# A change to a kernel

A Trainium2 kernel in raw Bass. Each change is traced through the code before it is run; then its result is given, and at the end why.

## The inputs

From the reference program:

~~~python
D_MODEL = 1024
BATCH = 1
SEQ = 512
DEPTH = 1
EPS = 1e-6
SGU_CHUNK = 128
SGU_GROUPS = 8
SGU_WIDTH = D_MODEL
SGU_GROUP_DIM = SGU_WIDTH // SGU_GROUPS
GLA_HEADS = 4
GLA_DK = D_MODEL // 2
GLA_DV = D_MODEL
GLA_HEAD_DK = GLA_DK // GLA_HEADS
GLA_HEAD_DV = GLA_DV // GLA_HEADS
GLA_LOWRANK = 16
GLA_GATE_NORMALIZER = 16.0
GLA_CHUNK = 64
D_FF = -(-(8 * D_MODEL) // (3 * 256)) * 256
IN_SIZES = (SGU_WIDTH, SGU_WIDTH, GLA_DK, GLA_DK, GLA_DV, GLA_DV, GLA_LOWRANK, D_MODEL, D_MODEL)
IN_COLS = 2 * SGU_WIDTH + 2 * GLA_DK + 2 * GLA_DV + GLA_LOWRANK + 2 * D_MODEL
kernel_name = "hybrid_gmlp_gla_gated_merge"
_drawn_inputs = setup_inputs
def setup_inputs(seed: int = 0) -> dict:
    key = jax.random.key(seed)
    ks = jax.random.split(key, 24)
    L = DEPTH
    nrm = jax.random.normal
    def dense(k, fan_in, fan_out):
        return nrm(k, (L, fan_in, fan_out), jnp.float32) * fan_in ** -0.5
    def gain(k, d):
        return 1.0 + 0.05 * nrm(k, (L, d), jnp.float32)
    return {
        "x": nrm(ks[0], (BATCH, SEQ, D_MODEL), jnp.float32),
        "norm1_w": gain(ks[1], D_MODEL),
        "w_in": dense(ks[2], D_MODEL, IN_COLS),
        "b_in": 0.02 * nrm(ks[3], (L, IN_COLS), jnp.float32),
        "sgu_ln_w": gain(ks[4], SGU_WIDTH),
        "sgu_ln_b": 0.02 * nrm(ks[5], (L, SGU_WIDTH), jnp.float32),
        "sgu_w": 0.5 * SGU_CHUNK ** -0.5 * nrm(ks[6], (L, SGU_GROUPS, SGU_CHUNK, SGU_CHUNK), jnp.float32),
        "sgu_b": 1.0 + 0.1 * nrm(ks[7], (L, SGU_GROUPS, SGU_CHUNK), jnp.float32),
        "w_gk2": dense(ks[8], GLA_LOWRANK, GLA_DK),
        "b_gk": 0.1 * nrm(ks[9], (L, GLA_DK), jnp.float32),
        "gla_norm_w": gain(ks[10], GLA_HEAD_DV),
        "w_branch_a": dense(ks[11], SGU_WIDTH, D_MODEL),
        "w_branch_b": dense(ks[12], GLA_DV, D_MODEL),
        "w_out": dense(ks[13], D_MODEL, D_MODEL),
        "norm2_w": gain(ks[14], D_MODEL),
        "w_ffn_gate": dense(ks[15], D_MODEL, D_FF),
        "w_ffn_up": dense(ks[16], D_MODEL, D_FF),
        "w_ffn_down": dense(ks[17], D_FF, D_MODEL),
        "final_norm_w": 1.0 + 0.05 * nrm(ks[18], (D_MODEL,), jnp.float32),
    }
def setup_inputs(seed=0):
    import zlib
    import numpy as np
    out = dict(_drawn_inputs(seed))
    spreads = {}
    factors = {'b_in': 3.514,
     'sgu_ln_w': 8.0,
     'sgu_ln_b': 38.011,
     'b_gk': 4.032,
     'gla_norm_w': 3.379,
     'sgu_b': 2.785,
     'norm2_w': 2.834}
    for name, (base, spread) in spreads.items():
        noise = np.random.default_rng([zlib.crc32(name.encode()), seed]).standard_normal(out[name].shape)
        drawn = base * np.exp(spread * noise) if base else spread * noise
        out[name] = __import__('jax').numpy.asarray(drawn.astype(out[name].dtype))
    for name, factor in factors.items():
        out[name] = (out[name] * factor).astype(out[name].dtype)
    return out
~~~

## The kernel

This version passes the check below. Parts that the changes do not touch are left out, as marked.

~~~python
from contextlib import ExitStack
import numpy as np
import concourse.bass as bass
from concourse import mybir
ALU = mybir.AluOpType
ACT = mybir.ActivationFunctionType
F32 = mybir.dt.float32
F32R = mybir.dt.float32r
BF16 = mybir.dt.bfloat16
U8 = mybir.dt.uint8
P = 128
SEQ = 512
# ... lines 13 to 40 left out
DOWN_PAIRS = 2 * DOWN_CHUNKS
# ... lines 42 to 48 left out
BRANCH_PAIRS = 4
MERGE_PAIRS = GATE_PAIRS + BRANCH_PAIRS
LAST_FFN = MERGE_PAIRS + PAIRS
LAST_PAIR = LAST_FFN + DOWN_PAIRS
SKIPPED_MERGE = 2 * MERGE_PAIRS
W_DOWN = B_DOWN + SKIPPED_MERGE + 2 * PAIRS
SKIPPED = SKIPPED_MERGE + 2 * PAIRS + 2 * DOWN_PAIRS
MERGE_LOADS = ((MERGE_PAIRS + 1) // 2 * 16, MERGE_PAIRS // 2 * 16)
N_FORMED, N_HIGH, N_LOW = 11, 12, 9
A_FORMED, A_HIGH, A_LOW, A_REFILL, A_STORED = N_FORMED + 4, N_HIGH + 4, N_LOW + 4, 6, 64
K_QK, K_LR, K_R, K_U, K_GA, K_GB, K_BGK, K_GN, K_N1, K_N2, K_END = 0, 8, 9, 17, 25, 33, 41, 45, 47, 55, 63
# ... lines 60 to 66 stand in the diff
def build(nc, x, x_t, wstream, w_lr, cols, vbias, lnw, lnb, sgub, sgu_wt, w_gk2, ident_d, causal_d, finalw, out):
    with ExitStack() as ctx:
        def sb(name, kb, shape, dtype=F32):
            return nc.alloc_sbuf_tensor_at(name, shape, dtype, offset=BASE + int(kb * KB))
        def sem(name):
            return ctx.enter_context(nc.semaphore(name))
        def at(p, k, o=0):
            i, c = p
            return c * k + o if i is None else i * (2 * k) + (c * k + o)
        raw = [sb(f"raw{s}", 8 * s, [P, BLK]) for s in range(2)]
        w_hi = [sb(f"w_hi{s}", 16 + 8 * s, [P, BLK], F32R) for s in range(2)]
# ... lines 78 to 89 left out
        mcq = sb("mcq", 104, [P, 4, 2, HT])
        mp1 = sb("mp1", 176, [P, 2 * HT])
        mu2 = sb("mu2", 178, [P, 2 * HT])
        h = sb("h", 80, [P, TT, D])
        hn = sb("hn", 96, [P, 2, D])
        cq = sb("cq", 96, [P, 4, 2, HT])
# ... lines 96 to 98 left out
        u2 = sb("u2", 110, [P, 2 * HT])
        u3 = sb("u3", 205, [P, 2 * HT])
# ... lines 101 to 116 left out
        dq = [sb(f"dq{n}", kb, [P, 4, 2, HT]) for n, kb in enumerate((96, 112))]
# ... lines 118 to 126 left out
        SLOT = {"A11": 181, "S1": 189, "A22": 189, "S2": 197, "S4": 197, "S3": 32, "A12": 40}
# ... lines 128 to 185 left out
        down_sums = nc.dram_tensor("down_sums", (4 * DOWN_CHUNKS, P, 4 * HT), F32).ap()
        turned_sums = nc.dram_tensor("turned_sums", (4, P, 4 * HT), F32).ap()
        acc = ctx.enter_context(nc.psum_tensor("acc", [P, 8, HALF], F32))
        bank = [acc[:, b, :] for b in range(8)]
        chain = acc[:, 4:6, :].rearrange("p a (k n) -> p a k n", k=4)
        diff = acc[:, 6:8, :].rearrange("p a (k n) -> p a k n", k=4)
        row_chain = acc[:, 4:6, :].rearrange("p a (k n) -> p (a k) n", k=2)
        row_diff = acc[:, 6:8, :].rearrange("p a (k n) -> p (a k) n", k=2)
        def high_sums(banks):
            return acc[:, banks, 0:HT]
        def low_sums(banks):
# ... lines 197 to 203 stand in the diff
        xt_landed = [None] + [sem(f"xt_landed{q}") for q in range(1, 4)]
        first_half_hi, block0_low = sem("first_half_hi"), sem("block0_low")
        ffn_landed = [sem(f"ffn_landed{s}") for s in range(2)]
        quarter_landed = [sem(f"quarter_landed{hf}") for hf in range(2)]
        x0_landed = [sem(f"x0_landed{k}") for k in range(2)]
        xw_hi_ready, xw_ready = sem("xw_hi_ready"), sem("xw_ready")
        rms_stored, row_landed, xw_scaled = sem("rms_stored"), sem("row_landed"), sem("xw_scaled")
        h_landed, fw_landed, lr_landed = sem("h_landed"), sem("fw_landed"), sem("lr_landed")
        par_landed, ident_landed, gk2_landed = sem("par_landed"), sem("ident_landed"), sem("gk2_landed")
        vbias_landed, ln_landed = sem("vbias_landed"), sem("ln_landed")
        sgub_landed, swt_landed, causal_landed = sem("sgub_landed"), sem("swt_landed"), sem("causal_landed")
# ... lines 215 to 224 left out
        tile_done, tile_free = sem("tile_done"), sem("tile_free")
# ... lines 226 to 242 left out
        gate_done, up_done, sil_ready, act_ready = sem("gate_done"), sem("up_done"), sem("sil_ready"), sem("act_ready")
# ... lines 244 to 250 left out
        product_done, taken, joined = sem("product_done"), sem("taken"), sem("joined")
# ... lines 252 to 257 left out
        part_joined = sem("part_joined")
# ... lines 259 to 270 left out
        def _(sp):
# ... lines 272 to 348 left out
            for p in range(MERGE_PAIRS + 3, LAST_PAIR + 1):
# ... lines 350 to 361 left out
            pair_read((None, LAST_PAIR - 1))
# ... lines 363 to 379 left out
        def _(pool):
# ... lines 381 to 405 left out
            def a22_low(c, high, rows=False):
                plain("A22", c, high, rows)
            def weighted(p):
                u, sg = (p - GATE_PAIRS - 1) % 2, (sg_a, sg_b)[(p - GATE_PAIRS - 1) // 2]
                pool.wait_ge(gates_taken, 4 * GATE_PAIRS)
                pool.wait_ge(tile_free, 4 + 28)
                pool.wait_ge(joined, 5 * p)
                pool.wait_ge(taken, 2 * p)
                for g in range(2):
                    ts = slice(4 * u + 2 * g, 4 * u + 2 * g + 2)
                    half_tiles = sg[:, ts, :].rearrange("p a (h t) -> p (a h) t", h=2)
                    pool.tensor_tensor(half_tiles, mcq[:, :, g, :], half_tiles, ALU.mult).then_inc(branch_taken, 1)
# ... lines 418 to 442 left out
            def gated_pair(p):
                q = (p[0], p[1] - MERGE_PAIRS)
                pool.wait_ge(silp_ready, at(q, 1))
                pool.tensor_tensor(act[:, bass.ds(at(q, 2), 2), :].rearrange("p a (h t) -> p (a h) t", h=2),
                                   silp[:, :, :], cq[:, :, 1, :], ALU.mult).then_inc(pair_ready, 1)
# ... lines 448 to 455 left out
            def add_pair(p, halves=(0, 1)):
                pool.wait_ge(joined, 5 * p)
                pool.wait_ge(taken, 2 * p)
                n = (p - LAST_FFN - 1) % 2
                for i in halves:
                    c0 = n * HALF + i * HT
                    quarter = h[:, :, c0:c0 + HT]
                    pool.tensor_tensor(quarter, quarter, dq[(p - LAST_FFN - 1) % 2][:, 2 * i:2 * i + 2, :, :].rearrange("p j t c -> p (j t) c"),
                                       ALU.add).then_inc(h_added, 1)
# ... lines 465 to 474 left out
            def down_pair(p):
# ... lines 476 to 486 left out
                elif p < LAST_PAIR:
# ... lines 488 to 527 left out
            for p in range(LAST_FFN + 1, LAST_PAIR + 1):
                down_pair(p)
            pool.wait_ge(product_done, 7 * LAST_PAIR - 3)
            low(B_DOWN, 0, 8 * B_DOWN)
            add_pair(LAST_PAIR - 1, (1,))
            pool.wait_ge(product_done, 7 * LAST_PAIR - 2)
            low(B_DOWN + 1, 1, 8 * B_DOWN)
            add_pair(LAST_PAIR)
            low(N_BLKS - 1, 0, 16 * (N_BLKS // 2))
        @block.scalar
        def _(a):
# ... lines 539 to 623 left out
            def queries_or_keys(i):
                for j in range(2):
                    for t in range(2):
                        n = 2 * j + t
                        a.wait_ge(tile_done, i * 4 + (n + 1))
                        a.activation(qk[:, i * 4 + n, :], bank[n][:, :], ACT.Identity,
                                     bias=par[:, i * 4 + (K_QK + n):i * 4 + (K_QK + n) + 1]).then_inc(tile_free, 1)
# ... lines 631 to 647 left out
            with a.Fori(0, HEADS) as i:
                def silu_r(t):
                    a.wait_ge(tile_done, i * 4 + (8 + t + 1))
                    a.activation(yb[:, bass.ds(i * 2 + t, 1), :], bank[t][:, :].unsqueeze(1), ACT.Silu,
                                 bias=par[:, bass.ds(i * 2 + (K_R + t), 1)]).then_inc(tile_free, 1)
# ... lines 653 to 664 left out
                a.activation(ya[:, bass.ds(i * 2, 1), :], bank[0][:, :].unsqueeze(1), ACT.Gelu_apprx_tanh,
                             bias=par[:, bass.ds(i * 2 + K_U, 1)]).then_inc(tile_free, 1)
# ... lines 667 to 669 left out
                a.activation(ya[:, bass.ds(i * 2 + 1, 1), :], bank[1][:, :].unsqueeze(1), ACT.Gelu_apprx_tanh,
                             bias=par[:, bass.ds(i * 2 + (K_U + 1), 1)]).then_inc(tile_free, 1)
# ... lines 672 to 684 left out
            def a21_copy(c, landed, rows=False, u2=None):
                a.wait_ge(k1_landed[c], landed)
                if u2 is not None:
                    a.wait_ge(joined, u2)
# ... lines 689 to 696 left out
            def a22_high(c, n, rows=False):
                plain_high("A22", c, k2_landed, n, rows)
            def s_high(name, src, formed, rows=False):
                a.wait_ge(s_formed, formed)
                if rows:
                    src = row_diff if name == "S3" else row_chain
                a.activation(high_of(name, rows), src, ACT.Copy).then_inc(op_high, 1)
            def gate_tile(n):
# ... lines 705 to 707 left out
                a.activation(sg[:, t, :], bank[n][:, :], ACT.Sigmoid, bias=par[:, kc + t:kc + t + 1]).then_inc(tile_free, 1)
# ... lines 709 to 713 left out
            s_high("S1", chain, 1)
            gate_tile(2)
            s_high("S2", chain, 2)
            s_high("S3", diff, 3)
# ... lines 718 to 720 left out
            def gates_of(p):
                a.wait_ge(joined, 5 * p)
# ... lines 723 to 725 left out
                for g, (sg, kc) in enumerate(((sg_a, K_GA), (sg_b, K_GB))):
                    for half in range(2):
                        t = 2 * p + half
                        a.activation(sg[:, t, :].rearrange("p (h t) -> p h t", h=2), mcq[:, 2 * half:2 * half + 2, g, :], ACT.Sigmoid,
                                     bias=par[:, kc + t:kc + t + 1]).then_inc(gates_taken, 1)
            def merge_p1(p):
                a.wait_ge(product_done, 7 * p - 6)
                if p > 1:
                    a.wait_ge(joined, 5 * p - 9)
                a.activation(mp1[:, :], bank[0][:, :], ACT.Copy).then_inc(taken, 1)
            def merge_c11(p):
# ... lines 737 to 743 left out
                a.activation(mcq[:, 0, :, :], bank[0][:, :].rearrange("p (g t) -> p g t", g=2), ACT.Copy).then_inc(taken, 1)
            def refill(p, product, y, ks, ts):
                a.wait_ge(product_done, 7 * p + product - 7)
# ... lines 747 to 763 left out
            def merge_pair(p):
# ... lines 765 to 784 left out
                s_high("S4", chain, 4 * p)
                if p < MERGE_PAIRS:
                    a.wait_ge(s_low, 3 if p == 1 else 4 * p - 3)
                    a21_copy(1 - c, nn, u2=5 * p - 4)
# ... lines 789 to 803 left out
                if p < MERGE_PAIRS:
                    a.wait_ge(product_done, 7 * p - 1)
                    s_high("S1", chain, 4 * p + 1)
                    s_high("S3", diff, 4 * p + 2)
# ... lines 808 to 814 left out
            a.wait_ge(joined, 5 * MERGE_PAIRS)
# ... lines 816 to 860 left out
            s_high("S1", chain, 4 * MERGE_PAIRS + 1)
# ... lines 862 to 867 left out
            s_high("S3", diff, 4 * MERGE_PAIRS + 3)
            a12_high(0, MERGE_LOADS[0] + 16)
            t_split(3, xt_hi[:, 0:4, HT:SEQ])
            def pair_silu(p):
                a.wait_ge(joined, at(p, 5))
                a.wait_ge(taken, at(p, 2))
                a.activation(silp[:, :, :], cq[:, :, 0, :], ACT.Silu).then_inc(silp_ready, 1)
            def take_p1(p, first=False):
                a.wait_ge(product_done, at(p, 7, 1 - 7))
                if not first:
                    a.wait_ge(joined, at(p, 5, 1 - 10))
                a.activation(p1[:, :], bank[0][:, :], ACT.Copy).then_inc(taken, 1)
            def take_c11(p, first=False):
# ... lines 881 to 883 left out
                a.activation(cq[:, 0, :, :], bank[0][:, :].rearrange("p (g t) -> p g t", g=2), ACT.Copy).then_inc(taken, 1)
            def act_high(m, s):
                a.activation(ah[s][:, :, :], act[:, K_PLAIN + 2 * m:K_PLAIN + 2 * m + 2, :], ACT.Copy).then_inc(ah_ready, 1)
            def pair(p, c, n, nn, first=False, renewed=None, q=None):
# ... lines 888 to 900 left out
                s_high("S4", chain, at(p, 4))
# ... lines 902 to 912 left out
                s_high("S1", chain, at(p, 4, 1), rows)
                s_high("S3", diff, at(p, 4, 2), rows)
# ... lines 915 to 925 left out
            def act_x(p, product, m, ks, ts):
                a.wait_ge(product_done, 7 * p + product - 7)
# ... lines 928 to 934 left out
            def down_c11(p):
# ... lines 936 to 942 left out
                a.activation(dq[(p - LAST_FFN - 1) % 2][:, 0, :, :], bank[0][:, :].rearrange("p (g t) -> p g t", g=2), ACT.Copy).then_inc(taken, 1)
            def down_pair(p):
                c, m = p % 2, (p - LAST_FFN - 1) // 2
                n, nn = loads(p), loads(p + 1)
                ends, last = p == LAST_FFN + 2, p == LAST_PAIR
# ... lines 948 to 962 left out
                s_high("S4", chain, 4 * p, True)
                if last:
                    act_high(1, 1)
                    a.wait_ge(plain_low, 3 * LAST_PAIR)
                    down_high(B_DOWN, 0, s_formed, 4 * LAST_PAIR)
                    down_high(B_DOWN + 1, 1, s_formed, 4 * LAST_PAIR)
# ... lines 969 to 979 left out
                if not last:
                    a.wait_ge(product_done, 7 * p - 1)
                    s_high("S1", chain, 4 * p + 1, True)
                    s_high("S3", diff, 4 * p + 2, True)
# ... lines 984 to 988 left out
            a.wait_ge(act_ready, 2)
# ... lines 990 to 992 left out
            for p in range(LAST_FFN + 1, LAST_PAIR + 1):
                down_pair(p)
            a.wait_ge(joined, 5 * LAST_PAIR)
# ... lines 996 to 1015 left out
        def _(v):
# ... lines 1017 to 1055 left out
            def values(i):
                for t in range(TT):
                    for hf in range(2):
                        v.wait_ge(acc_done, i * 8 + (2 * t + hf + 1))
                        cs = slice(hf * HALF, (hf + 1) * HALF)
                        v.scalar_tensor_tensor(vgs[:, i, t, cs], bank[2 * t + hf][:, :], rstd[:, t:t + 1],
                                               vbias_bc[:, i, cs], ALU.mult, ALU.add).then_inc(acc_free, 1)
# ... lines 1063 to 1082 left out
            x21, x22 = xw[:, 4:8, 0:HT], xw[:, 4:8, HT:SEQ]
# ... lines 1084 to 1086 left out
            v.tensor_tensor(tx[1][:, :, :], x22, tx[0][:, :, :], ALU.subtract).then_inc(t_formed, 1)
            v.tensor_tensor(tx[2][:, :, :], x22, x12, ALU.subtract).then_inc(t_formed, 1)
# ... lines 1089 to 1095 left out
            v.scalar_tensor_tensor(glr[c1, :], bank[4][c1, :], par[c1, K_LR:K_LR + 1], glr[c1, :],
                                   ALU.add, ALU.subtract).then_inc(glr_ready, 1)
# ... lines 1098 to 1113 left out
            for hd in range(HEADS):
                v.wait_ge(zabs_ready, hd + 1)
                v.tensor_scalar(g[:, hd, :], bank[4 + hd][:, :], par[:, K_BGK + hd:K_BGK + hd + 1], 0.0,
                                ALU.add, ALU.min).then_inc(zmin_ready, 1)
# ... lines 1118 to 1125 left out
            def shift_values():
                for t in range(TT):
                    v.wait_ge(vscaled, t + 1)
                    v.tensor_tensor(vgs[:, 1, t, :], vgs[:, 1, t, :], lnb_bc[:, :], ALU.add).then_inc(vn_ready, 2)
            def sums(i):
                v.tensor_tensor_scan(cum[:, :, :].rearrange("p c t -> p (c t)"), keep[:, :],
                                     g[:, bass.ds(i, 1), :].rearrange("p a t -> p (a t)"), 0.0,
                                     ALU.mult, ALU.add).then_inc(cum_ready, 1)
# ... lines 1134 to 1138 left out
            for i in range(HEADS):
                v.wait_ge(exp_ready, i * 3 + 1)
                v.wait_ge(tile_free, 4 + 8)
# ... lines 1142 to 1166 left out
                for n in range(TT - 1):
# ... lines 1168 to 1171 left out
                    else:
                        v.wait_ge(state_ready, i * 3 + n)
                        v.scalar_tensor_tensor(state[:, n, :], state[:, n - 1, :], pair_decay[:, n:n + 1], kv,
                                               ALU.mult, ALU.add).then_inc(state_ready, 1)
                def bias_mixed(q):
                    v.wait_ge(mixed_done, i * 2 + (q + 1))
                    m = bank[4 - q][:, :].rearrange("p (n t) -> p n t", n=TT)
                    v.tensor_tensor(m, m, sgub_bc[:, bass.ds(i * 2 + q, 1), :].broadcast_to([P, TT, P]), ALU.add
                                    ).then_inc(mixed_biased, 1)
                def gate_mixed(q):
                    v.wait_ge(mixed_biased, i * 2 + (q + 1))
                    v.wait_ge(tile_free, i * 4 + (4 + 8 + 3 + q))
# ... lines 1184 to 1186 left out
                v.tensor_tensor(bank[5][:, :], bank[5][:, :], rs[:, :], ALU.add).then_inc(osq_ready, 1)
# ... lines 1188 to 1206 left out
            def form_s1(c, landed, copied, rows=False):
# ... lines 1208 to 1210 left out
                v.tensor_tensor(ch, df, weights_of("A22", c, rows), ALU.add).then_inc(s_formed, 1)
# ... lines 1212 to 1220 left out
            def s_low_of(name, src, high, rows=False):
                v.wait_ge(op_high, high)
                if rows:
                    src = row_diff if name == "S3" else row_chain
# ... lines 1225 to 1229 left out
            s_low_of("S1", chain, 2)
# ... lines 1231 to 1236 left out
            s_low_of("S3", diff, 4)
# ... lines 1238 to 1265 left out
                lo = mt_lo[n][:, :, :] if n < 3 else xt_lo[:, 0:4, HT:SEQ]
                v.wait_ge(t_high, 4 * m + 4 + n + 1)
                v.tensor_tensor(lo, src, hi, ALU.subtract).then_inc(t_low, 1)
            def join_wide(dst, banks, other, joins):
                v.tensor_tensor(dst, low_sums(banks), other, ALU.add).then_inc(part_joined, 1)
                v.wait_ge(part_joined, joins)
                return v.tensor_tensor(dst, high_sums(banks), dst, ALU.add)
            def merge_u2(p):
                v.wait_ge(product_done, 7 * p - 4)
                v.wait_ge(taken, 2 * p - 1)
                join_wide(halves_of(mu2), SECOND_SUM, halves_of(mp1), JOINS * p + (1 - JOINS)).then_inc(joined, 1)
# ... lines 1277 to 1283 stand in the diff
            def merge_c22(p):
                if 2 <= p <= GATE_PAIRS + 1:
                    v.wait_ge(gates_taken, 4 * (p - 1))
# ... lines 1287 to 1299 stand in the diff
                v.tensor_tensor(sg_a[:, ts, :], sg_a[:, ts, :], sg_b[:, ts, :], ALU.add).then_inc(msum_ready, 1)
            def low_out():
                v.wait_ge(hi_ready, B_OUT + 1)
                v.wait_ge(product_done, 7 * MERGE_PAIRS - 3)
                v.tensor_tensor(w_lo[0][:, :], raw_out[0][:, :], w_hi[0][:, :], ALU.subtract).then_inc(lo_ready, 1)
            def merged_low(u):
                v.wait_ge(mg_hi_ready, u + 1)
                if u == 2:
                    v.wait_ge(lo_ready, B_OUT + 2)
                ts = slice(2 * u, 2 * u + 2)
                v.tensor_tensor(mg_lo[:, ts, :], sg_a[:, ts, :], mg_hi[:, ts, :], ALU.subtract).then_inc(mg_ready, 1)
            def merge_pair(p):
# ... lines 1312 to 1314 left out
                if p == 6:
                    merge_c12(5)
                    form_s2(c)
                    s_low_of("S3", diff, 7 * p - 4)
# ... lines 1319 to 1336 left out
                s_low_of("S4", chain, 7 * p)
# ... lines 1338 to 1359 left out
                if not last:
                    s_low_of("S1", chain, 7 * p + 2)
                    if p != 5:
                        s_low_of("S3", diff, 7 * p + 3)
# ... lines 1364 to 1371 left out
            def residual(t, n0):
                for hf in range(2):
                    v.wait_ge(acc_done, n0 + 2 * t + hf + 1)
                    hs = h[:, t, hf * HALF:(hf + 1) * HALF]
                    v.tensor_tensor(hs, bank[2 * t + hf][:, :], hs, ALU.add).then_inc(acc_free, 1)
# ... lines 1377 to 1406 left out
            s_low_of("S1", chain, 7 * MERGE_PAIRS + 2)
            v.wait_ge(s_low, 4 * MERGE_PAIRS + 1)
            form_s2(0)
            def first_gated(t):
                v.wait_ge(sil_ready, t + 1)
                v.wait_ge(up_done, t + 1)
                v.tensor_tensor(act[:, t, :], bank[2 + t][:, :], sil[:, t, :], ALU.mult).then_inc(act_ready, 1)
# ... lines 1414 to 1420 left out
            form_s4(0)
            ffn_t_low(2, tb_lo[2][:, :, :], tb_hi[2][:, :, :])
            s_low_of("S3", diff, 7 * MERGE_PAIRS + 4)
            v.wait_ge(t_formed, N_FORMED + 2)
            v.tensor_tensor(tf[3][:, :, :], b21, tf[1][:, :, :], ALU.subtract).then_inc(t_formed, 1)
            ffn_t_low(3, xt_lo[:, 0:4, HT:SEQ], xt_hi[:, 0:4, HT:SEQ])
            def join_u2(p, first=False):
                v.wait_ge(product_done, at(p, 7, 3 - 7))
                v.wait_ge(taken, at(p, 2, -1))
                if first:
# ... lines 1431 to 1440 stand in the diff
            def join_c22(p, first=False):
# ... lines 1442 to 1454 stand in the diff
                                ).then_inc(al_ready, 1)
            def act_sums(q):
                m = (q - FIRST_SUMS) // 2
                x11, x12, x21, x22 = act_quarters(m)
                t1, t2, t3, t4 = (act_sum[k][:, :, :] for k in SUM_TILES[m])
                if q == FIRST_SUMS:
                    v.wait_ge(pair_ready, 3)
                    v.tensor_tensor(t1, x12, x11, ALU.subtract).then_inc(t_formed, 1)
                    v.wait_ge(t_formed, A_FORMED + 1)
                    v.tensor_tensor(t2, x22, t1, ALU.subtract).then_inc(t_formed, 1)
                if q == FIRST_SUMS + 1:
                    v.wait_ge(t_formed, A_FORMED + 2)
                    v.wait_ge(t_stored, A_STORED + 32)
                    v.tensor_tensor(t3, x22, x12, ALU.subtract).then_inc(t_formed, 1)
                    v.tensor_tensor(t4, x21, t2, ALU.subtract).then_inc(t_formed, 1)
                if q == FIRST_SUMS + 2:
                    v.wait_ge(pair_ready, 7)
                    v.wait_ge(t_stored, A_STORED + 64)
                    v.tensor_tensor(t1, x12, x11, ALU.subtract).then_inc(t_formed, 1)
                    v.tensor_tensor(t3, x22, x12, ALU.subtract).then_inc(t_formed, 1)
                if q == FIRST_SUMS + 3:
                    v.wait_ge(t_formed, A_FORMED + 5)
                    v.wait_ge(t_stored, A_STORED + 64 + 32)
                    v.tensor_tensor(t2, x22, t1, ALU.subtract).then_inc(t_formed, 1)
                    v.wait_ge(t_formed, A_FORMED + 7)
                    v.tensor_tensor(t4, x21, t2, ALU.subtract).then_inc(t_formed, 1)
            def act_t_low_of(m, n):
                v.wait_ge(t_high, A_HIGH + 4 * m + n + 1)
                v.tensor_tensor(tb_lo[n][:, :, :], sum_raw[n][:, :, :], tb_hi[n][:, :, :], ALU.subtract).then_inc(t_low, 1)
            def pair(p, c, nn, first=False, q=None):
                nn, rows = nn + MERGE_LOADS[1 - c], q == PAIRS
                if not first:
                    form_s2(c)
                    join_c12((p[0], p[1] - 1))
                    s_low_of("S2", chain, at(p, 7, 5 - 7))
                    v.wait_ge(s_low, at(p, 4, 3 - 4))
# ... lines 1491 to 1497 stand in the diff
                if not first:
                    join_u3(p)
                join_c22(p, first)
                if q == PAIRS:
                    act_t_low_of(0, 0)
                form_s3(1 - c, rows)
                if q == PAIRS:
# ... lines 1505 to 1511 stand in the diff
                v.wait_ge(s_low, at(p, 4, 1))
            def down_c22(p):
                if p == LAST_FFN + 1:
                    v.wait_ge(pair_ready, PAIRS)
                elif p == LAST_FFN + 2:
                    v.wait_ge(refill_low, A_REFILL + 1)
# ... lines 1518 to 1533 stand in the diff
                renewed = p in (LAST_FFN + 1, LAST_FFN + 3)
                if not renewed:
                    form_s2(c, True)
                if p == LAST_FFN + 1:
                    join_c12((None, p - 1))
                else:
                    down_c12(p - 1)
                if renewed:
                    form_s2(c, True)
                    s_low_of("S3", diff, 7 * p - 4, True)
# ... lines 1544 to 1547 left out
                s_low_of("S4", chain, 7 * p, True)
# ... lines 1549 to 1553 left out
                join_u3((None, p))
# ... lines 1555 to 1564 left out
                if not last:
                    s_low_of("S1", chain, 7 * p + 2, True)
                    if not ends:
                        s_low_of("S3", diff, 7 * p + 3, True)
# ... lines 1569 to 1575 left out
            for p in range(LAST_FFN + 1, LAST_PAIR + 1):
                down_pair(p)
            down_c12(LAST_PAIR)
# ... lines 1579 to 1581 left out
            for t in range(TT):
                v.wait_ge(tile_paused, t + 1)
                for hf in range(2):
                    b = bank[2 * t + hf][:, :]
                    v.tensor_tensor(b, b, h[:, t, hf * HALF:(hf + 1) * HALF], ALU.add).then_inc(residual_in, 1)
# ... lines 1587 to 1605 left out
        def _(pe):
# ... lines 1607 to 1699 left out
            def queries_or_keys(i):
                for j in range(2):
                    arrived(i * 2 + (B_QK + j))
                    for t in range(2):
                        n = 2 * j + t
                        pe.wait_ge(tile_free, i * 4 + (n + 1))
                        tile_T(bank[n][:, :], wk(w_hi, j), wk(w_lo, j), t, xt_hi, xt_lo).then_inc(tile_done, 1)
            pe.wait_ge(acc_free, 8 + 16)
            pe.sem_inc(tile_free, 4)
# ... lines 1709 to 1718 left out
            for i in range(HEADS):
                def gate_tile(j, t):
                    n = 2 * j + t
                    pe.wait_ge(tile_free, i * 4 + (8 + n + 3))
# ... lines 1723 to 1774 left out
                pe.wait_ge(tile_free, (i + 1) * 4 + 11 if i < HEADS - 1 else 4 + 24)
# ... lines 1776 to 1793 left out
            x22, t4 = xt[:, :, 4:8, HT:SEQ], xt[:, :, 0:4, HT:SEQ]
            def product(name, x, b, start):
                wh, wl = op_hi[name], op_lo[name]
                for g in range(2):
                    dst = bank[b][:, g * HT:(g + 1) * HT]
                    for k in range(4):
                        pe.matmul(dst, wh[:, g, k, :], x[:, 0, k, :], start=(start and g == 0 and k == 0), stop=False,
                                  skip_group_check=True)
                        pe.matmul(dst, wh[:, g, k, :], x[:, 1, k, :], start=False, stop=False, skip_group_check=True)
                        mm = pe.matmul(dst, wl[:, g, k, :], x[:, 0, k, :], start=False, stop=(k == 3),
                                       skip_group_check=True)
                mm.then_inc(product_done, 1)
            def wide_product(name, x, banks, start):
                wh, wl = op_hi[name], op_lo[name]
                for g in range(2):
                    both = halves_of(bank[banks[g]])
                    for k in range(4):
                        pe.matmul(both, wh[:, g, k, :], x[:, :, k, :], start=(start and k == 0), stop=False,
                                  skip_group_check=True)
                        mm = pe.matmul(both[:, 0, :], wl[:, g, k, :], x[:, 0, k, :], start=False, stop=(k == 3),
                                       skip_group_check=True)
                mm.then_inc(product_done, 1)
            mt1, mt2, mt3 = (t[:, :, :, :] for t in mt)
            def merge_pair(p):
                renewed = {4: 0, 6: 1}.get(p)
                pe.wait_ge(op_high, 7 * p - 6)
                pe.wait_ge(plain_low, 3 * p - 2)
                if p == 1:
                    pe.wait_ge(tile_free, 4 + 25)
                else:
                    pe.wait_ge(taken, 2 * p - 2)
                if renewed is not None:
                    pe.wait_ge(refill_low, 3 * renewed + 1)
                product("A11", x11, 0, True)
# ... lines 1828 to 1839 stand in the diff
                if renewed is not None:
                    pe.wait_ge(t_low, 4 * renewed + 3)
                wide_product("S2", mt2, (6, 7), True)
                pe.wait_ge(s_low, 4 * p - 1)
                if p == 1:
                    pe.wait_ge(first_t_low, 3)
# ... lines 1846 to 1852 stand in the diff
                    pe.wait_ge(refill_low, 3 * renewed + 2)
                product("A12", x21, 0, False)
                pe.wait_ge(plain_low, 3 * p)
                pe.wait_ge(joined, 5 * p - 3)
                if p == 1:
# ... lines 1858 to 1869 stand in the diff
                arrived(B_OUT + j)
                pe.wait_ge(mg_ready, j + 1)
                ks = slice(2 * j, 2 * j + 2)
# ... lines 1873 to 1878 stand in the diff
                    if j == 3 and t >= 2:
                        turn(hn[:, t - 2, :], 2 * (t - 2), t - 2)
                if j == 3:
                    pe.wait_ge(ident_landed, 32)
                block_N(j % 2, mg_hi[:, ks, :], mg_lo[:, ks, :], j == 0, j == 3, quarters_taken, turn_h)
            s0, s1 = slice(0, SEQ // 2), slice(SEQ // 2, SEQ)
            arrived(B_FFN)
            pe.wait_ge(xt_hi_ready, 4 + 3)
            wh, wl = wk(w_hi, 0), wk(w_lo, 0)
            for t in range(2):
# ... lines 1889 to 1925 left out
                tile_T(bank[2 + t][:, s1], wk(w_hi, 1), wk(w_lo, 1), t, xt_hi, xt_lo, s1).then_inc(up_done, 1)
            t1, t2, t3 = (t[:, :, :, :] for t in tb)
            def pair(p, first=False):
                pe.wait_ge(op_high, p * 7 + (1 - 7))
                pe.wait_ge(plain_low, p * 3 + (1 - 3))
                if first:
                    pe.wait_ge(sil_ready, 1)
                else:
                    pe.wait_ge(taken, p * 2 - 2)
                product("A11", x11, 0, True)
# ... lines 1936 to 1945 stand in the diff
                    pe.wait_ge(sil_ready, 2)
                if first:
                    product("S2", t2, 1, True)
                else:
                    wide_product("S2", t2, (6, 7), True)
                pe.wait_ge(s_low, p * 4 + (3 - 4))
# ... lines 1952 to 1958 stand in the diff
                pe.wait_ge(plain_low, p * 3)
# ... lines 1960 to 1969 stand in the diff
            def down_product(name, x, b, start):
                wh, wl = row_hi[name], row_lo[name]
                for t in range(2):
                    dst = bank[b][:, t * HT:(t + 1) * HT]
                    ts = slice(t * P, (t + 1) * P)
                    for k in range(4):
                        pe.matmul(dst, x[:, 0, k, ts], wh[:, k, :], start=(start and t == 0 and k == 0), stop=False,
                                  skip_group_check=True)
                        pe.matmul(dst, x[:, 0, k, ts], wl[:, k, :], start=False, stop=False, skip_group_check=True)
                        mm = pe.matmul(dst, x[:, 1, k, ts], wh[:, k, :], start=False, stop=(k == 3),
                                       skip_group_check=True)
                mm.then_inc(product_done, 1)
            def wide_down_product(name, x, banks, start):
                for t in range(2):
                    both = halves_of(bank[banks[t]])
                    ts = slice(t * P, (t + 1) * P)
                    for k in range(4):
                        pe.matmul(both, x[:, 0, k, ts], row[name][:, :, k, :], start=(start and k == 0), stop=False,
                                  skip_group_check=True)
                        mm = pe.matmul(both[:, 0, :], x[:, 1, k, ts], row_hi[name][:, k, :], start=False, stop=(k == 3),
                                       skip_group_check=True)
                mm.then_inc(product_done, 1)
            def down_pair(p):
                m = (p - LAST_FFN - 1) // 2
                renewed = p in (LAST_FFN + 1, LAST_FFN + 3)
                pe.wait_ge(op_high, 7 * p - 6)
                pe.wait_ge(plain_low, 3 * p - 2)
                pe.wait_ge(taken, 2 * p - 2)
                if renewed:
                    pe.wait_ge(refill_low, A_REFILL + 5 * m + 1)
                down_product("A11", x11, 0, True)
                pe.wait_ge(s_low, 4 * p - 3)
# ... lines 2002 to 2008 stand in the diff
                wide_down_product("S2", t2, (6, 7), True)
# ... lines 2010 to 2016 stand in the diff
                    pe.wait_ge(refill_low, A_REFILL + 5 * m + 3)
                down_product("A12", x21, 0, False)
                pe.wait_ge(plain_low, 3 * p)
# ... lines 2020 to 2031 stand in the diff
                arrived(m + B_DOWN)
                pe.wait_ge(al_ready, m + 1)
# ... lines 2034 to 2039 stand in the diff
                        pe.wait_ge(residual_in, 2 * t + 2)
                block_N(s, ah[s], al[s], first, last, free, pause=pause, resumed=last)
            down(0, 0, first=True)
            down(PLAIN_BLKS - 2, 1, pause=True)
            down(PLAIN_BLKS - 1, 0, last=True)
def _t_block(w, c0):
    return w[:, c0:c0 + 256].reshape(KD, P, 256).transpose(1, 0, 2).reshape(P, BLK)
def _n_block(w, j, c0=0):
    return w[256 * j:256 * (j + 1), c0:c0 + D].reshape(2, P, D).transpose(1, 0, 2).reshape(P, BLK)
def _tiles(v):
    return v.reshape(-1, P).T
# ... lines 2051 to 2055 left out
        at = [slice(None)] * a.ndim
        at[axis] = slice(32 * c, 32 * c + LOWRANK)
# ... lines 2058 to 2106 left out
~~~

## The check

Each version is built for the chip and then run in the instruction-level simulator with its race detector on. The run must end, and the outputs must be finite and agree with the reference within bounds. A version can fail by a data race, a semaphore race, a deadlock, NaN or inf, wrong values, a read of memory that it has not written, or a refusal by the build. The simulator fills memory that was never written with NaN and refuses most reads of bytes that still belong to an earlier tile.

## Change 1, to the kernel above

~~~diff
--- before.py
+++ after.py
@@ -60,7 +60,7 @@
 SUM_TILES = (20, 18, 16, 18), (18, 20, 20, 18)
 SUM_ORDER = (0, 1, 2, 3), (0, 2, 1, 3)
 FIRST_SUMS = 6
-JOINS = 1
+JOINS = 3
 WARM_UP = 10
 KB = 1024
 BASE = 16512
@@ -197,7 +197,7 @@
             return acc[:, banks, HT:HALF]
         def halves_of(t):
             return t[:, :].rearrange("p (a t) -> p a t", a=2)
-        SECOND_SUM = slice(6, 8)
+        LAST_ROW, SECOND_SUM = slice(1, 3), slice(6, 8)
         raw_landed = [sem(f"raw_landed{s}") for s in range(2)]
         hi_ready, lo_ready, block_used = sem("hi_ready"), sem("lo_ready"), sem("block_used")
         x_landed = [sem(f"x_landed{t}") for t in range(TT)]
@@ -1277,7 +1277,7 @@
             def merge_u3(p):
                 v.wait_ge(product_done, 7 * p - 3)
                 v.wait_ge(joined, 5 * p - 4)
-                v.tensor_tensor(u3[:, :], bank[3][:, :], mu2[:, :], ALU.add).then_inc(joined, 1)
+                join_wide(halves_of(u3), LAST_ROW, halves_of(mu2), JOINS * p + (2 - JOINS)).then_inc(joined, 1)
             def merge_quarter(n, b, u):
                 return v.tensor_tensor(mcq[:, n, :, :], bank[b][:, :].rearrange("p (g t) -> p g t", g=2),
                                        u[:, :].rearrange("p (g t) -> p g t", g=2), ALU.add)
@@ -1287,13 +1287,13 @@
                 elif p > 1:
                     v.wait_ge(branch_taken, 2 * (p - GATE_PAIRS - 1))
                 v.wait_ge(joined, 5 * p - 3)
-                merge_quarter(3, 2, u3).then_inc(joined, 1)
+                merge_quarter(3, 3, u3).then_inc(joined, 1)
             def merge_c21(p):
                 v.wait_ge(product_done, 7 * p - 1)
-                merge_quarter(2, 3, mu2).then_inc(joined, 1)
+                join_wide(mcq[:, 2, :, :], LAST_ROW, halves_of(mu2), JOINS * p).then_inc(joined, 1)
             def merge_c12(p):
                 v.wait_ge(product_done, 7 * p)
-                merge_quarter(1, 2, mu2).then_inc(joined, 1)
+                merge_quarter(1, 3, mu2).then_inc(joined, 1)
             def merged_sum(u):
                 v.wait_ge(branch_taken, 4 + u + 1)
                 ts = slice(2 * u, 2 * u + 2)
@@ -1431,10 +1431,13 @@
                     v.tensor_tensor(u2[:, :], bank[1][:, :], p1[:, :], ALU.add).then_inc(joined, 1)
                 else:
                     join_wide(halves_of(u2), SECOND_SUM, halves_of(p1), at(p, JOINS, 1 - 2 * JOINS)).then_inc(joined, 1)
-            def join_u3(p):
+            def join_u3(p, first=False):
                 v.wait_ge(product_done, at(p, 7, 4 - 7))
                 v.wait_ge(joined, at(p, 5, 1 - 5))
-                v.tensor_tensor(u3[:, :], bank[3][:, :], u2[:, :], ALU.add).then_inc(joined, 1)
+                if first:
+                    v.tensor_tensor(u3[:, :], bank[2][:, :], u2[:, :], ALU.add).then_inc(joined, 1)
+                else:
+                    join_wide(halves_of(u3), LAST_ROW, halves_of(u2), at(p, JOINS, 2 - 2 * JOINS)).then_inc(joined, 1)
             def quarter(n, b, u):
                 return v.tensor_tensor(cq[:, n, :, :], bank[b][:, :].rearrange("p (g t) -> p g t", g=2),
                                        u[:, :].rearrange("p (g t) -> p g t", g=2), ALU.add)
@@ -1442,13 +1445,16 @@
                 if not first:
                     v.wait_ge(pair_ready, at((p[0], p[1] - MERGE_PAIRS), 1, -1))
                 v.wait_ge(joined, at(p, 5, 2 - 5))
-                quarter(3, 2, u3).then_inc(joined, 1)
-            def join_c21(p):
+                quarter(3, 3, u3).then_inc(joined, 1)
+            def join_c21(p, first=False):
                 v.wait_ge(product_done, at(p, 7, 6 - 7))
-                quarter(2, 3, u2).then_inc(joined, 1)
+                if first:
+                    quarter(2, 2, u2).then_inc(joined, 1)
+                else:
+                    join_wide(cq[:, 2, :, :], LAST_ROW, halves_of(u2), at(p, JOINS, 3 - 2 * JOINS)).then_inc(joined, 1)
             def join_c12(p):
                 v.wait_ge(product_done, at(p, 7))
-                quarter(1, 2, u2).then_inc(joined, 1)
+                quarter(1, 3, u2).then_inc(joined, 1)
             def act_low(m, s):
                 v.wait_ge(ah_ready, m + 1)
                 v.tensor_tensor(al[s][:, :, :], act[:, K_PLAIN + 2 * m:K_PLAIN + 2 * m + 2, :], ah[s][:, :, :], ALU.subtract
@@ -1491,7 +1497,7 @@
                     form_s4(c)
                 join_u2(p, first)
                 if first:
-                    join_u3(p)
+                    join_u3(p, True)
                 s_low_of("S4", chain, at(p, 7))
                 v.wait_ge(s_low, at(p, 4))
                 form_s1(1 - c, nn, at(p, 1, 1), rows)
@@ -1505,7 +1511,7 @@
                     act_t_low_of(0, 1)
                 elif q is not None:
                     act_sums(q)
-                join_c21(p)
+                join_c21(p, first)
                 s_low_of("S1", chain, at(p, 7, 2), rows)
                 if q != PAIRS:
                     s_low_of("S3", diff, at(p, 7, 3), rows)
@@ -1518,16 +1524,16 @@
                 else:
                     v.wait_ge(h_added, 2 * (p - LAST_FFN - 2))
                 v.wait_ge(joined, 5 * p - 3)
-                down_quarter(p, 3, 2, u3)
+                down_quarter(p, 3, 3, u3)
             def down_quarter(p, n, b, u):
                 v.tensor_tensor(dq[(p - LAST_FFN - 1) % 2][:, n, :, :], bank[b][:, :].rearrange("p (g t) -> p g t", g=2),
                                 u[:, :].rearrange("p (g t) -> p g t", g=2), ALU.add).then_inc(joined, 1)
             def down_c21(p):
                 v.wait_ge(product_done, 7 * p - 1)
-                down_quarter(p, 2, 3, u2)
+                join_wide(dq[(p - LAST_FFN - 1) % 2][:, 2, :, :], LAST_ROW, halves_of(u2), JOINS * (p - 1)).then_inc(joined, 1)
             def down_c12(p):
                 v.wait_ge(product_done, 7 * p)
-                down_quarter(p, 1, 2, u2)
+                down_quarter(p, 1, 3, u2)
             def down_pair(p):
                 c, m = p % 2, (p - LAST_FFN - 1) // 2
                 ends, last = p == LAST_FFN + 2, p == LAST_PAIR
@@ -1828,12 +1834,12 @@
                 pe.wait_ge(s_low, 4 * p - 3)
                 if p == 1:
                     pe.wait_ge(first_t_low, 1)
-                    pe.wait_ge(tile_free, 4 + 27)
+                    pe.wait_ge(tile_free, 4 + 28)
                 else:
                     pe.wait_ge(joined, 5 * p - 5)
                 if renewed is not None:
                     pe.wait_ge(t_low, 4 * renewed + 2)
-                product("S1", mt1, 2, True)
+                product("S1", mt1, 3, True)
                 pe.wait_ge(s_low, 4 * p - 1)
                 if p == 1:
                     pe.wait_ge(first_t_low, 2)
@@ -1846,7 +1852,7 @@
                     pe.wait_ge(tile_free, 4 + 28)
                 if renewed is not None:
                     pe.wait_ge(t_low, 4 * renewed + 4)
-                product("S3", mt3, 3, True)
+                wide_product("S3", mt3, (1, 2), True)
                 pe.wait_ge(plain_low, 3 * p - 1)
                 pe.wait_ge(taken, 2 * p - 1)
                 if renewed is not None:
@@ -1858,12 +1864,12 @@
                     pe.wait_ge(t_low, 1)
                 if renewed is not None:
                     pe.wait_ge(t_low, 4 * renewed + 5)
-                product("A22", t4, 3, False)
+                wide_product("A22", t4, (1, 2), False)
                 pe.wait_ge(s_low, 4 * p)
                 pe.wait_ge(joined, 5 * p - 2)
                 if renewed is not None:
                     pe.wait_ge(refill_low, 3 * renewed + 3)
-                product("S4", x22, 2, False)
+                product("S4", x22, 3, False)
             for p in range(1, MERGE_PAIRS + 1):
                 merge_pair(p)
             for j in range(4):
@@ -1873,6 +1879,7 @@
                 def quarters_taken(t):
                     if j == 0 and t == 0:
                         pe.wait_ge(taken, 2 * MERGE_PAIRS)
+                        pe.wait_ge(joined, 5 * MERGE_PAIRS - 1)
                     if j == 0 and t == 1:
                         pe.wait_ge(joined, 5 * MERGE_PAIRS)
                 def turn_h(t):
@@ -1936,10 +1943,10 @@
                 pe.wait_ge(s_low, p * 4 + (1 - 4))
                 if first:
                     pe.wait_ge(t_low, N_LOW + 1)
-                    pe.wait_ge(act_ready, 1)
+                    pe.wait_ge(act_ready, 2)
                 else:
                     pe.wait_ge(joined, p * 5 - 5)
-                product("S1", t1, 2, True)
+                product("S1", t1, 3, True)
                 pe.wait_ge(s_low, p * 4 + ((2 if first else 3) - 4))
                 if first:
                     pe.wait_ge(t_low, N_LOW + 2)
@@ -1952,7 +1959,10 @@
                 if first:
                     pe.wait_ge(t_low, N_LOW + 3)
                     pe.wait_ge(act_ready, 2)
-                product("S3", t3, 3, True)
+                if first:
+                    product("S3", t3, 2, True)
+                else:
+                    wide_product("S3", t3, (1, 2), True)
                 pe.wait_ge(plain_low, p * 3 - 1)
                 pe.wait_ge(taken, p * 2 - 1)
                 product("A12", x21, 0, False)
@@ -1960,10 +1970,13 @@
                 pe.wait_ge(joined, p * 5 + (2 - 5))
                 if first:
                     pe.wait_ge(t_low, N_LOW + 4)
-                product("A22", t4, 3, False)
+                if first:
+                    product("A22", t4, 2, False)
+                else:
+                    wide_product("A22", t4, (1, 2), False)
                 pe.wait_ge(s_low, p * 4)
                 pe.wait_ge(joined, p * 5 + (3 - 5))
-                product("S4", x22, 2, False)
+                product("S4", x22, 3, False)
             pair(MERGE_PAIRS + 1, True)
             with pe.Fori(MERGE_PAIRS + 2, LAST_FFN + 1) as p:
                 pair(p)
@@ -2002,7 +2015,7 @@
                 pe.wait_ge(joined, 5 * p - 5)
                 if renewed:
                     pe.wait_ge(t_low, A_LOW + 2 * m + 1)
-                down_product("S1", t1, 2, True)
+                down_product("S1", t1, 3, True)
                 pe.wait_ge(s_low, 4 * p - 1)
                 if renewed:
                     pe.wait_ge(t_low, A_LOW + 2 * m + 2)
@@ -2010,7 +2023,7 @@
                 pe.wait_ge(s_low, 4 * p - 1)
                 if renewed:
                     pe.wait_ge(refill_low, A_REFILL + 5 * m + 2)
-                down_product("S3", t3, 3, True)
+                wide_down_product("S3", t3, (1, 2), True)
                 pe.wait_ge(plain_low, 3 * p - 1)
                 pe.wait_ge(taken, 2 * p - 1)
                 if renewed:
@@ -2020,12 +2033,12 @@
                 pe.wait_ge(joined, 5 * p - 3)
                 if renewed:
                     pe.wait_ge(refill_low, A_REFILL + 5 * m + 4)
-                down_product("A22", t4, 3, False)
+                wide_down_product("A22", t4, (1, 2), False)
                 pe.wait_ge(s_low, 4 * p)
                 pe.wait_ge(joined, 5 * p - 2)
                 if renewed:
                     pe.wait_ge(refill_low, A_REFILL + 5 * m + 5)
-                down_product("S4", x22, 2, False)
+                down_product("S4", x22, 3, False)
             for p in range(LAST_FFN + 1, LAST_PAIR + 1):
                 down_pair(p)
             def down(m, s, first=False, last=False, pause=False):
@@ -2034,6 +2047,7 @@
                 def free(t):
                     if first and t == 0:
                         pe.wait_ge(taken, 2 * LAST_PAIR)
+                        pe.wait_ge(joined, 5 * LAST_PAIR - 1)
                     if first and t == 1:
                         pe.wait_ge(joined, 5 * LAST_PAIR)
                     if last:
~~~

### Trace

1. Hunks in order.
 - `JOINS` goes 1 to 3; it sets the `part_joined` thresholds.
 - `LAST_ROW = slice(1, 3)` names banks 1 and 2.
 - Vector `merge_u3`: was bank 3, now a wide join over banks 1, 2.
 - `merge_c22` and `merge_c12`: bank 2 to bank 3. `merge_c21`: wide join.
 - `join_u3`, `join_c21`: `first` reads bank 2 plainly, otherwise a wide join. `join_c22`, `join_c12`: bank 3. The calls pass `first`.
 - `down_c22`, `down_c12`: bank 3. `down_c21`: wide join.
 - PE merge: S1 and S4 to bank 3, S3 and A22 wide to (1, 2), and the first wait goes from `tile_free` 31 to 32.
 - `quarters_taken` and `free` gain a `joined` wait.
 - PE FFN: same move, with a plain bank 2 in the first pair and `act_ready` 2 for S1.
 - PE down: same move, with `wide_down_product`.

2. Is the sum still the same? Products per pair are A11, S1, S2, S3, A12, A22, S4. u3 = u2 + S3, c22 = u3 + S1, c21 = u2 + (S3 + A22), c12 = u2 + (S1 + S4). After the change, bank 3 holds S1 then S1+S4, and banks 1, 2 hold S3 then S3+A22. Each reader names the bank that its product now fills. The pairings agree.

3. Is the wide layout right? `wide_product` puts group g in `banks[g]`: columns 0:HT take wh·x_hi plus wl·x_hi, columns HT:HALF take wh·x_lo. `join_wide` adds `low_sums`, then `high_sums`, over banks 1 and 2, giving [P, 2, HT] with g leading. `halves_of(u3)`, `halves_of(mu2)` and `mcq[:, 2, :, :]` are all [P, 2, HT] in that order. In `wide_down_product`, token tile t goes to `banks[t]` and the low half holds x_hi·w_lo; x_lo·w_hi joins the high half. Three terms, as before. Each DVE instruction has one PSUM input and the other in SBUF, so the PSUM rule of the Trainium skill is kept.

4. Accumulation bits. S3 wide has start at k == 0 for each g, each in its own bank, so one clear per bank. The Trainium skill says that a start clears the whole 2 KiB bank; the only other live content of banks 1 and 2 would have to be older data. A22 wide has start False on bits that S3 set over all 512 columns, so it adds. Bank 3: S1 clears at g == 0, k == 0, and S4 adds. Moving size is 2×256 = 512, one bank.

5. `part_joined` counts. Merge p = 1: u2 waits 3·1−2 = 1, u3 waits 2, c21 waits 3. p = 2: 4, 5, 6. Last merge M: 3M−2, 3M−1, 3M. The FFN pair M+1 is `first`: u2, u3 and c21 are all plain, so the count stays 3M. p = M+2: `at(p, 3, -5)` = 3M+1, u3 with offset −4 = 3M+2, c21 with −3 = 3M+3. A loop trip covers two pairs through `i * (2 * k)`, step 6, which matches. Down: u3 through `join_u3((None, p))` = 3p−4, c21 `JOINS * (p - 1)` = 3p−3. Every wait equals exactly the increments issued so far on the same engine, so none is early and none is stuck.

6. `joined` order within a pair: u2 = 5p−4, u3 = 5p−3, c22 = 5p−2, c21 = 5p−1, c12 = 5p. The new joins increment `joined` only on their second instruction, and the first has completed by the `part_joined` wait. One increment each, so the count of 5 per pair stands.

7. Can PE overwrite banks 1, 2 or 3 under a reader?
 - A22 into (1, 2) follows `joined` 5p−3, the end of u3.
 - S4 into bank 3 follows `joined` 5p−2, the end of c22's read.
 - Next S1 into bank 3 follows `joined` 5p−5, which is c12 of p−1 and also c21 of p−1. S3 into (1, 2) comes after that wait on the same queue.
 - Reader side: u3 waits product 7p−3, c21 waits 7p−1, c12 waits 7p. c22 waits `joined` 5p−3, which implies product 4, so S1 is done.
 Bank 2 was once freed by c12; now c21 frees it, and is covered.

8. First merge pair. S1 into bank 3 waits `tile_free` 4+28, all four gate tiles; S3 into 1 and 2 comes later. Could this deadlock, the scalar engine needing product S1 before the fourth gate tile? Printed: `s_high("S1")`, `gate_tile(2)`, `s_high("S2")`, `s_high("S3")`, then lines 718 to 720 left out. The S highs shown wait for `s_formed`. A22 shares its slot with S1 and would need product 2, but its high for a pair belongs with the later work; the fourth gate tile's line is not printed. No printed line makes a cycle.

9. First FFN pair. Bank 0 is free at `sil_ready` 1, bank 1 at `sil_ready` 2, banks 2 and 3 at `act_ready` 1 and 2. S1 into bank 3 waits `act_ready` 2, S2 into bank 1 waits `sil_ready` 2, S3 into bank 2 waits `act_ready` 2. `first_gated(1)` needs `up_done` 2 and `sil_ready` 2, both from work issued before the pair, so the earlier wait makes no printed cycle. u2 reads bank 1, u3 bank 2, c22 bank 3, c21 bank 2, c12 bank 3: all match. At M+2, S3 wide overwrites bank 1, whose u2 read is `joined` 5M+1, below the wait of 5M+5.

10. Exits. After merge, `block_N` starts on banks 0, 1 at t = 0 and 2, 3 at t = 1. Bank 1 now has c21 as reader; `joined` 5M−1 covers it. Bank 2 and bank 3 are covered by 5M. c21 of M needs only product 7M−1, already issued. The same holds for `free(t)` with LAST_PAIR.

11. SBUF hazards of the two-step writes. u3 is now written by the first step: its last reader is c22 of p−1 (5p−7), under the wait of 5p−4. `mcq[:, 2]` and `cq[:, 2]` are written after c22's waits on `gates_taken`, `branch_taken` or `pair_ready`; dq follows `h_added`. The consumers wait for 5p. The wide products read the same halves of x and w as the plain ones, under the same waits.

12. Names. `row["S3"]` and `row["A22"]` are needed by `wide_down_product`; `row` is defined in left-out lines, and only `row["S2"]` is shown in use, though `row_hi` and `row_lo` had S3 and A22. `t4` and `t3` are 4-D as before. `join_wide` is defined ahead of every caller.

13. Weighing. Riskiest is the new use of bank 1 across phase borders; `pe.wait_ge(joined, 5 * MERGE_PAIRS - 1)` and its LAST_PAIR twin close it, with `joined` 5p−5 between pairs. What remains open is only unprinted: `row` and lines 718 to 720. The forecast is a pass.

Verdict before the run: it passes the check (chance of passing: 88 in 100).

### Result

The version passed the check. It also gave the right result on a Trainium2 chip.

## Why change 1 passed

A near version failed with a data race:

~~~text
PsumBankConflict: PSUM bank conflict (core 0): PE WRITE(acc) and the earlier DVE READ(acc) both use PSUM bank 1, partitions 0-31, and nothing orders them: the earlier instruction is DVE instruction #322 and engine PE is only synchronized with DVE instructions through #321.
Prior Instruction I-2551 : DVE TensorTensor wait:S[product_done]>=48 out=[dt.float32@mcq_68_set+1024:[[2048, 128], [1, 512]]] in=[dt.float32@acc_set+768:[[4096, 128], [1024, 2], [1, 256]], dt.float32@mu2_70_set:[[512, 128], [1, 512]]] op=AluOpType.add  update:S[part_joined]++1
[cut]
~~~

From that version to this one (the hunks that bear on the fault; 15 others are left out):

~~~diff
--- before.py
+++ after.py
@@ -198,5 +198,5 @@
         def halves_of(t):
             return t[:, :].rearrange("p (a t) -> p a t", a=2)
-        LAST_ROW, SECOND_SUM = slice(1, 4, 2), slice(6, 8)
+        LAST_ROW, SECOND_SUM = slice(1, 3), slice(6, 8)
         raw_landed = [sem(f"raw_landed{s}") for s in range(2)]
         hi_ready, lo_ready, block_used = sem("hi_ready"), sem("lo_ready"), sem("block_used")
@@ -1880,4 +1880,5 @@
                     if j == 0 and t == 0:
                         pe.wait_ge(taken, 2 * MERGE_PAIRS)
+                        pe.wait_ge(joined, 5 * MERGE_PAIRS - 1)
                     if j == 0 and t == 1:
                         pe.wait_ge(joined, 5 * MERGE_PAIRS)
@@ -2047,4 +2048,5 @@
                     if first and t == 0:
                         pe.wait_ge(taken, 2 * LAST_PAIR)
+                        pe.wait_ge(joined, 5 * LAST_PAIR - 1)
                     if first and t == 1:
                         pe.wait_ge(joined, 5 * LAST_PAIR)
~~~

The easiest place to break is the exit of the merge phase. Before the change, c21 read bank 3, so at `t == 0` the output projection needed only `pe.wait_ge(taken, 2 * MERGE_PAIRS)` for the banks it wrote. In both the near version and this one, the wide join of c21 reads bank 1.

The message shows that read: output `mcq_68_set+1024`, which is `mcq[:, 2]`; input `acc_set+768` with step 1024, so banks 1 and 3; and `update:S[part_joined]++1`. Its wait of 48 is `7 * p - 1` at p = 7, the last pair if `GATE_PAIRS` is 3, as the gate-tile indices imply. PE knows of DVE only through #321, while the read is #322. The PE write is unnamed; it is likely the first `block_N` write to bank 1, at `t == 0`, since S4, the only product after c21's, does not write that bank.

The added `pe.wait_ge(joined, 5 * MERGE_PAIRS - 1)` closes it: c21 raises `joined` to that value on its second add, after the `part_joined` wait has confirmed the first. c12, on bank 3, is covered by `5 * MERGE_PAIRS` at `t == 1`. `free` gets the same pair of waits; its absence alone was not run. The message states the race, and the PSUM page the bank × quadrant rule.

The trace in hindsight. The forecast was right. Step 10 decided it: it names c21 as the new reader of bank 1 and the wait of 5M−1 that covers it, which is where the near version raced.

Step 11 has one false phrase, "dq follows `h_added`". `down_c22` does so only from LAST_FFN+3; LAST_FFN+1 waits on `pair_ready` and LAST_FFN+2 on `refill_low`. The other counts, recounted, hold: `part_joined` 3p−2, 3p−1, 3p in the merge and 3p−5, 3p−4, 3p−3 after it; u2 of the first FFN pair at `joined` 5M+1, below 5M+5.

Step 8 (lines 718 to 720) and step 12 (`row`) rested on left-out lines; the pass settles both for the simulator.

To carry over. When a change gives a PSUM bank a new Vector reader, check the first TensorE write to that bank in the next phase too: its wait must cover that reader's completion, not only those of the bank's earlier readers.
